# A change to a kernel

A Trainium2 kernel in raw Bass for eight cores. Each change is traced through the code before it is run; then its result is given, and at the end why.

## The inputs

From the reference program:

~~~python
D_MODEL = 1024
BATCH = 8
SEQ = 4096
DEPTH = 1
GRID_W = 64
CTX_LEN = 256
EPS = 1e-6
LRU_WIDTH = 1280
LRU_BLOCKS = 8
LRU_BLOCK_DIM = LRU_WIDTH // LRU_BLOCKS
LRU_C = 8.0
CONV_WIDTH = 4
CONV_LEFT = 2
HEAD_DIM = 128
N_HEADS = D_MODEL // HEAD_DIM
N_KV_HEADS = 2
GROUP = N_HEADS // N_KV_HEADS
ATTN_WIDTH = N_HEADS * HEAD_DIM
KV_WIDTH = N_KV_HEADS * HEAD_DIM
ROPE_AXIS_DIM = HEAD_DIM // 2
ROPE_THETA = 10000.0
Q_BLOCK = 128
FFN_HIDDEN = ((8 * D_MODEL + 3 * 256 - 1) // (3 * 256)) * 256
IN_WIDTHS = (LRU_WIDTH, LRU_WIDTH, ATTN_WIDTH, KV_WIDTH, KV_WIDTH, D_MODEL, D_MODEL)
IN_COLS = 2 * LRU_WIDTH + ATTN_WIDTH + 2 * KV_WIDTH + 2 * D_MODEL
kernel_name = 'hybrid_rglru_gqa_dit_block'
def setup_inputs(seed: int = 0) -> dict:
    key = jax.random.key(seed)
    ks = jax.random.split(key, 24)
    def nrm(k, shape, scale):
        return jax.random.normal(k, shape, jnp.float32) * scale
    u = jax.random.uniform(ks[10], (DEPTH, 2, LRU_WIDTH), jnp.float32, minval=0.9, maxval=0.999)
    p = u ** (1.0 / LRU_C)
    lam = jnp.log(p) - jnp.log1p(-p)
    return {
        'x': nrm(ks[0], (BATCH, SEQ, D_MODEL), 1.0),
        'c': nrm(ks[1], (BATCH, D_MODEL), 1.0),
        'ctx': nrm(ks[2], (BATCH, CTX_LEN, D_MODEL), 1.0),
        'c_ctx': nrm(ks[3], (D_MODEL,), 1.0),
        'w_mod': nrm(ks[4], (DEPTH, D_MODEL, 6 * D_MODEL), 0.5 * D_MODEL ** -0.5),
        'b_mod': nrm(ks[5], (DEPTH, 6 * D_MODEL), 0.01),
        'norm_mix': 1.0 + nrm(ks[6], (DEPTH, D_MODEL), 0.02),
        'w_in': nrm(ks[7], (DEPTH, D_MODEL, IN_COLS), D_MODEL ** -0.5),
        'conv_w': nrm(ks[8], (DEPTH, CONV_WIDTH, LRU_WIDTH), CONV_WIDTH ** -0.5),
        'conv_b': nrm(ks[9], (DEPTH, LRU_WIDTH), 0.01),
        'lru_wa': nrm(ks[11], (DEPTH, 2, LRU_BLOCKS, LRU_BLOCK_DIM, LRU_BLOCK_DIM), LRU_BLOCK_DIM ** -0.5),
        'lru_ba': nrm(ks[12], (DEPTH, 2, LRU_WIDTH), 0.01),
        'lru_wx': nrm(ks[13], (DEPTH, 2, LRU_BLOCKS, LRU_BLOCK_DIM, LRU_BLOCK_DIM), LRU_BLOCK_DIM ** -0.5),
        'lru_bx': nrm(ks[14], (DEPTH, 2, LRU_WIDTH), 0.01),
        'lru_lambda': lam,
        'q_norm': 1.0 + nrm(ks[15], (DEPTH, HEAD_DIM), 0.02),
        'k_norm': 1.0 + nrm(ks[16], (DEPTH, HEAD_DIM), 0.02),
        'w_out_lru': nrm(ks[17], (DEPTH, LRU_WIDTH, D_MODEL), LRU_WIDTH ** -0.5),
        'w_out_attn': nrm(ks[18], (DEPTH, ATTN_WIDTH, D_MODEL), ATTN_WIDTH ** -0.5),
        'w_out': nrm(ks[19], (DEPTH, D_MODEL, D_MODEL), D_MODEL ** -0.5),
        'norm_ffn': 1.0 + nrm(ks[20], (DEPTH, D_MODEL), 0.02),
        'w_ffn_in': nrm(ks[21], (DEPTH, D_MODEL, 2 * FFN_HIDDEN), D_MODEL ** -0.5),
        'w_ffn_out': nrm(ks[22], (DEPTH, FFN_HIDDEN, D_MODEL), FFN_HIDDEN ** -0.5),
    }
~~~

## The kernel

This version passes the check below. Parts that the changes do not touch are left out, as marked.

~~~python
from contextlib import ExitStack
import numpy as np
import ml_dtypes
import concourse.bass as bass
import concourse.mybir as mybir
from concourse.ap import AP
from concourse.bass_utils import run_bass_kernel_spmd
F32 = mybir.dt.float32
BF16 = mybir.dt.bfloat16
AF = mybir.ActivationFunctionType
ALU = mybir.AluOpType
CE = ("pe", "act", "dve", "pool")
ALLE = ("pe", "act", "dve", "pool", "sp")
D = 1024
L = 4096
NCTX = 256
T = NCTX + L
LW = 1280
HID = 2816
EPS = 1e-6
NP = 196
WIN = 456
NWIN = 9
def hpush(h, x):
    h.append(x)
    i = len(h) - 1
    while i > 0:
        p = (i - 1) // 2
        if h[p] <= h[i]:
            break
        h[p], h[i] = h[i], h[p]
        i = p
# ... lines 33 to 52 left out
    def __init__(self):
        self.w = None
        self.rs = []
# ... lines 56 to 58 left out
ISSUE = {"sp": 0.34, "act": 0.12, "pool": 0.56}
SETS = {}
class Sched:
    QSEMS = {"sp": (0, 48), "pool": (48, 16), "act": (64, 12)}
    def __init__(self, n_dma_sems=76):
        self.ops = []
        self.nd = n_dma_sems
        self.seg = 0
        self.cand = None
        self.epoch = 0
    def add(self, eng, fn, reads=(), writes=(), dma=False, dur=0.1, lat=0.2, tset=None):
# ... lines 70 to 72 left out
        op.dma = dma
# ... lines 74 to 104 left out
    def schedule(self):
        ops = self.ops
# ... lines 107 to 123 left out
        order = []
        def release(op):
            if op.epoch is not None and op.epoch > cur_epoch[0]:
                held.setdefault(op.epoch, []).append(op)
                return
            hpush(pend[op.eng], (op.ready, op.prio))
# ... lines 130 to 133 left out
        while n < len(ops):
# ... lines 135 to 150 left out
            if not av:
                while pe_ and pe_[0][0] <= s:
                    hpush(av, hpop(pe_)[1])
            op = ops[hpop(av)]
            op.start = s
            if op.dma:
# ... lines 157 to 183 left out
    def _wait(self, eng, d, waits):
        key, val = d.sig
        kn = self.known[eng]
        if kn.get(key, 0) >= val:
            return
        waits.append((key, val))
        if key[0] == "c":
            d.signal = True
        for k, v in d.clock.items():
            if kn.get(k, 0) < v:
                kn[k] = v
    def finalize(self, order):
# ... lines 196 to 230 left out
        fin = Op()
        fin.eng = "sp"
        fin.fn = None
        fin.dma = False
        fin.signal = False
        fin.waits = []
        for d in dma_last:
            if d is not None:
                self._wait("sp", d, fin.waits)
        self.streams["sp"].append(fin)
    def emit(self, nc):
        self.schedule()
# ... lines 243 to 254 left out
        with ExitStack() as st:
            sems = {}
            for e in CE:
                sems[("c", e)] = st.enter_context(nc.semaphore("s_" + e))
            for i in range(self.nd):
                sems[("d", i)] = st.enter_context(nc.semaphore("s_d%d" % i))
            block = st.enter_context(nc.Block())
            def run(ename, eobj):
                for op in self.streams[ename]:
                    for key, v in op.waits:
                        val = valmap[key[1]][v] if key[0] == "c" else v
                        eobj.wait_ge(sems[key], val)
                    if op.fn is None:
                        continue
                    ins = op.fn(eobj)
                    if op.dma:
                        ins.then_inc(sems[op.sig[0]], 16)
                    elif op.signal:
                        ins.then_inc(sems[op.sig[0]], 1)
            @block.sync
            def _(e):
                run("sp", e)
            @block.tensor
            def _(e):
                run("pe", e)
            @block.scalar
            def _(e):
                run("act", e)
            @block.vector
            def _(e):
                run("dve", e)
            @block.gpsimd
            def _(e):
                run("pool", e)
class Arena:
    def __init__(self, nc, base=17408, limit=229376):
        self.nc = nc
        self.cur = base
        self.limit = limit
        self.n = 0
        self.peak = base
        self.recs = []
        self.ghost = []
    def alloc(self, shape, dtype, name="t"):
# ... lines 299 to 307 left out
        ghost = []
        for (a, b, regs) in self.recs:
            if a < off + nbytes and off < b:
                for r in regs:
                    if r.w is not None:
                        ghost.append(r.w)
                    ghost.extend(r.rs)
        self.ghost = ghost
        self.span = (off, off + nbytes)
        self.off = off
        return self.nc.alloc_sbuf_tensor_at("%s_%d" % (name, self.n), list(shape), dtype, offset=off)
    def own(self, regs):
        self.recs.append((self.span[0], self.span[1], list(regs)))
        for r in regs:
            r.rs = r.rs + self.ghost
    def buf(self, shape, dtype, name="t"):
        b = TB(self.alloc(shape, dtype, name))
        self.own([b.r])
        return b
    def mark(self):
        return self.cur
    def reset(self, m):
        self.cur = m
class TB:
    __slots__ = ("t", "r")
    def __init__(self, t):
        self.t = t
        self.r = Reg()
class Rot:
    def __init__(self, items):
        self.items = items
        self.i = 0
    def next(self):
        it = self.items[self.i]
        self.i = (self.i + 1) % len(self.items)
        return it
def rev_ap(ap2d):
    apl = [list(x) for x in ap2d.ap]
    n = apl[-1][1]
    st = apl[-1][0]
    apl[-1] = [-st, n]
    return AP(ap2d.tensor, ap2d.offset + (n - 1) * st, apl)
def build_nc(debug=False):
    nc = bass.Bass("TRN2", target_bir_lowering=False)
    def din(name, shape, dt=F32):
        return nc.dram_tensor(name, list(shape), dt, kind="ExternalInput").ap()
    ctxT_d = din("ctxT", [D, NCTX])
    pp_d = din("pp", [128, NP])
    wmod_d = din("w_mod", [D, 6 * D])
    win_d = din("w_in", [48, 128, 1024])
    wv_d = din("w_v", [128, 2048])
    wg_d = din("wg", [10, 2, 128, 1280])
    wol_d = din("w_out_lru", [8, 128, 1280])
# ... lines 361 to 368 left out
    out_d = nc.dram_tensor("outT", [D, L], F32, kind="ExternalOutput").ap()
    kind = "ExternalOutput" if debug else "Internal"
    def dscr(name, shape, dt):
        return nc.dram_tensor(name, list(shape), dt, kind=kind).ap()
# ... lines 373 to 380 left out
    RD_d = dscr("RD", [8, 8, 512], F32)
    rXC = [[Reg() for _ in range(NWIN + 1)] for _ in range(10)]
    rXCB = [[Reg() for _ in range(NWIN + 1)] for _ in range(10)]
    rQ = [[Reg() for _ in range(8)] for _ in range(8)]
    rT = [[Reg() for _ in range(4)] for _ in range(16)]
    rKT = [[Reg() for _ in range(9)] for _ in range(2)]
    rV = [Reg() for _ in range(34)]
    rZ = [[Reg() for _ in range(4)] for _ in range(10)]
    rRD = [Reg() for _ in range(8)]
    S = Sched()
    ar = Arena(nc)
    ps2 = [nc.alloc_psum_tensor("psq%d" % i, [128, 1024], F32) for i in range(4)]
# ... lines 393 to 396 left out
    def fsz(a):
        n = 1
        for s in a.shape[1:]:
            n *= s
        return n
    def dma(q, out, in_, reads=(), writes=(), **kw):
        n = 1
        for s in out.shape:
            n *= s
        nb = n * (4 if in_.dtype == F32 else 2)
        return S.add(q, lambda e: e.dma_start(out=out, in_=in_, **kw), reads, writes, dma=True, dur=nb / 230e3, lat=2.2)
    TSET = {AF.Exp: frozenset("EN"), AF.Tanh: frozenset("EG"), AF.Ln: frozenset("N"), AF.Sqrt: frozenset("S"),
            AF.Gelu_apprx_tanh: frozenset("G")}
    def act(out, in_, func, reads=(), writes=(), **kw):
        nap = sum(1 for k in ("scale", "bias") if k in kw and not isinstance(kw[k], (int, float)))
        return S.add("act", lambda e: e.activation(out=out, in_=in_, func=func, **kw), reads, writes,
                     dur=0.17 + 0.000833 * fsz(out) + 0.09 * nap, lat=0.25, tset=TSET.get(func))
    def mm(out, lhsT, rhs, start, stop, reads=(), writes=()):
        n = fsz(out)
        if rhs.dtype == F32:
            d = max(0.36, 0.0013 * n)
        else:
            d = max(0.065, 0.14 if n == 256 else 0.000418 * n)
        return S.add("pe", lambda e: e.matmul(out, lhsT=lhsT, rhs=rhs, start=start, stop=stop), reads, writes, dur=d, lat=0.3)
    def edur(eng, n, c):
        return 0.1 + n * (2.5e-3 if eng == "pool" else c)
    def tt(eng, out, in0, in1, op, reads=(), writes=()):
        return S.add(eng, lambda e: e.tensor_tensor(out=out, in0=in0, in1=in1, op=op), reads, writes,
                     dur=edur(eng, fsz(out), 1.13e-3))
    def ts1(eng, out, in0, s1, op, reads=(), writes=()):
        return S.add(eng, lambda e: e.tensor_single_scalar(out=out, in_=in0, scalar=s1, op=op), reads, writes,
                     dur=edur(eng, fsz(out), 1.05e-3))
    def stt(out, in0, scalar, in1, op0, op1, reads=(), writes=()):
        return S.add("dve", lambda e: e.scalar_tensor_tensor(out=out, in0=in0, scalar=scalar, in1=in1, op0=op0, op1=op1), reads, writes,
                     dur=edur("dve", fsz(out), 1.15e-3))
    def recip(out, in_, reads=(), writes=()):
        return S.add("dve", lambda e: e.reciprocal(out=out, in_=in_), reads, writes, dur=0.1 + 6.4e-3 * fsz(out))
    def scan(out, d0, d1, initial, reads=(), writes=()):
        return S.add("dve", lambda e: e.tensor_tensor_scan(out=out, data0=d0, data1=d1, initial=initial, op0=ALU.mult, op1=ALU.add),
                     reads, writes, dur=0.1 + 2.12e-3 * fsz(out))
    def memset(eng, ap_, val, writes=()):
        return S.add(eng, lambda e: e.memset(ap_, val), (), writes, dur=0.15)
    def cast(eng, out, in_, reads=(), writes=()):
        if eng == "act":
            return act(out, in_, AF.Copy, reads, writes)
        return S.add(eng, lambda e: e.tensor_copy(out=out, in_=in_), reads, writes,
                     dur=0.1 + fsz(out) * (1.1e-3 if eng == "pool" else 0.7e-3))
    cst = ar.buf([128, 128], F32, "cst")
    ident = cst.t[:, 0:128]
# ... lines 446 to 449 left out
    modC = ar.buf([128, 48], F32, "modC")
    cols = ar.buf([128, 24], F32, "cols")
    lc = ar.buf([128, 80], F32, "lc")
    dma("sp", cst.t[:, :], cst_d[:, :], writes=[cst.r])
    dma("sp", pp.t[:, :], pp_d[:, :], writes=[pp.r])
    memset("pool", onesb.t[:, :], 1.0, writes=[onesb.r])
    memset("pool", onesf.t[:, :], 1.0, writes=[onesf.r])
    blk64 = ar.buf([128, 128], BF16, "blk64")
    memset("dve", blk64.t[:, :], 0.0, writes=[blk64.r])
# ... lines 459 to 461 left out
    gh = ar.buf([128, 16], F32, "gh")
    memset("pool", sel8.t[:, :, :], 0.0, writes=[sel8.r])
    for h in range(8):
        memset("pool", sel8.t[:, h, h:h + 1], 1.0, writes=[sel8.r])
    sc2 = ar.buf([128, 8, 2], F32, "sc2")
    mrow = ar.buf([2, 256], F32, "mrow")
    persist_mark = ar.mark()
    wtiles_of_block = []
    def wtile(name, src_d, idx, n):
        dst = dscr("%s%d" % (name, idx), [128, n], BF16)
        wtiles_of_block.append((src_d[idx, :, :], dst, n, Reg()))
    for oc in range(8):
        wtile("WOL", wol_d, oc, 1280)
    for oc in range(8):
        wtile("WOA", woa_d, oc, 1024)
    for oc in range(8):
        wtile("WO", wo_d, oc, 1024)
    for c in range(22):
        wtile("WFI", wfi_d, c, 2048)
    for hf in range(16):
        wtile("WFO", wfo_d, hf, 1408)
    hL = ar.alloc([128, 8, L], BF16, "hL")
    hL_off = ar.off
    rH = [Reg() for _ in range(9)]
    ar.own(rH[1:])
    hT_mark = ar.mark()
    hC = ar.alloc([128, 8, NCTX], BF16, "hC")
    ar.own(rH[0:1])
    def hT(kc, col, n):
        if col < NCTX:
            return hC[:, kc, col:col + n]
        return hL[:, kc, col - NCTX:col - NCTX + n]
    xt0 = ar.buf([128, 8, 256], F32, "xt0")
    xt = ar.buf([128, 8, 512], F32, "xt")
    sqh = ar.buf([128, 4, 512], F32, "sqh")
    ssum = ar.buf([128, 512], F32, "ssum")
    rs = ar.buf([128, 512], F32, "rs")
    rs0 = ar.buf([128, 256], F32, "rs0")
    wuR = [Reg() for _ in range(10)]
    wu = ar.alloc([128, 10, 1024], BF16, "wu")
    ar.own(wuR)
    wq = ar.alloc([128, 12, 1024], BF16, "wq")
    wqR = [Reg() for _ in range(12)]
    ar.own(wqR)
    wq_off = ar.off
    cosb = ar.buf([128, 512], F32, "cosb")
    sinb = ar.buf([128, 512], F32, "sinb")
    xoR = Rot([ar.buf([128, WIN], F32, "xo") for _ in range(4)])
    xbR = Rot([ar.buf([128, WIN], BF16, "xb") for _ in range(3)])
    qsqR = Rot([ar.buf([128, 512], BF16, "qsq") for _ in range(4)])
    rrR = Rot([ar.buf([128, 512], F32, "rr") for _ in range(2)])
    qaR = Rot([ar.buf([128, 512], F32, "qa") for _ in range(4)])
    tqs = []
    for i in range(8):
        tqs.append(ar.buf([128, 512], F32, "tq"))
        if i == 0:
            tq_off = ar.off
    tR = Rot(tqs)
    qoR = Rot([ar.buf([128, 512], BF16, "qo") for _ in range(4)])
    voR = Rot([ar.buf([128, 256], BF16, "vo") for _ in range(2)])
    wms = [(nc.alloc_sbuf_tensor_at("wm%d" % i, [128, 8, 256], F32, offset=hL_off + i * 8192), [Reg()]) for i in range(8)]
    th = ar.buf([128, 16], F32, "th")
    spl = ar.buf([128, 20], F32, "spl")
    psU = Rot([ps[0], ps[1], ps[2]])
    psQ = Rot([ps[3], ps[4], ps[5], ps[6]])
    psS = ps[7]
    cc = pp.t[:, 176:192]
    act(th.t[:, :], cc, AF.Tanh, reads=[pp.r], writes=[th.r], scale=0.5)
    stt(th.t[:, :], th.t[:, :], 1.0, cc, ALU.add, ALU.mult, reads=[th.r, pp.r], writes=[th.r])
    for j in range(2):
        ts1("dve", sc2.t[:, :, j], th.t[:, j * 8:(j + 1) * 8], 0.5, ALU.mult, reads=[th.r], writes=[sc2.r])
    act(spl.t[:, :], pp.t[:, 154:174], AF.Exp, reads=[pp.r], writes=[spl.r], scale=-1.0)
    act(spl.t[:, :], spl.t[:, :], AF.Ln, reads=[spl.r], writes=[spl.r], bias=1.0)
    ts1("dve", lc.t[:, 0:20], spl.t[:, :], -4.0, ALU.mult, reads=[spl.r], writes=[lc.r])
    ts1("dve", lc.t[:, 40:60], pp.t[:, 114:134], 0.5, ALU.mult, reads=[pp.r], writes=[lc.r])
    ts1("dve", lc.t[:, 60:80], pp.t[:, 134:154], 0.5, ALU.mult, reads=[pp.r], writes=[lc.r])
    def mod_load(cc, slots):
        w, regs = slots[cc % len(slots)]
        dma("sp", w[:, :, :], wmod_d[:, cc * 256:(cc + 1) * 256].rearrange("(kc p) n -> p kc n", p=128), writes=regs)
    def mod_mm(cc, slots, rot):
        w, regs = slots[cc % len(slots)]
        p = rot.next()
        for kc in range(8):
            mm(p.t[0:2, 0:256], sc2.t[:, kc, :], w[:, kc, :], kc == 0, kc == 7, reads=regs + [sc2.r], writes=[p.r])
        cast("dve", mrow.t[:, :], p.t[0:2, 0:256], [p.r], [mrow.r])
        for i in range(2):
            mm(p.t[:, 256 + i * 2:258 + i * 2], mrow.t[0:2, i * 128:(i + 1) * 128], ident[0:2, 0:2], True, True,
               reads=[mrow.r, cst.r], writes=[p.r])
        o0 = cc * 2
        p3 = p.t[:, 256:260].rearrange("p (o j) -> p o j", j=2)
        tt("dve", modL.t[:, o0:o0 + 2], p3[:, :, 0], pp.t[:, o0:o0 + 2], ALU.add, reads=[p.r, pp.r], writes=[modL.r])
        tt("dve", modC.t[:, o0:o0 + 2], p3[:, :, 1], pp.t[:, o0:o0 + 2], ALU.add, reads=[p.r, pp.r], writes=[modC.r])
    tiles = [(0, 256)] + [(NCTX + i * 512, 512) for i in range(8)]
    def x_load(ti):
        c0, n = tiles[ti]
        src = ctxT_d if ti == 0 else xT_d[:, c0 - NCTX:c0 - NCTX + 512]
        xt_ = xt0 if ti == 0 else xt
        dma("sp", xt_.t[:, :, 0:n], src.rearrange("(k p) n -> p k n", p=128), writes=[xt_.r])
    def rope_load(ti):
        l0 = tiles[ti][0] - NCTX
        dma("sp", cosb.t[:, :], cos_d[:, l0:l0 + 512], writes=[cosb.r])
        dma("sp", sinb.t[:, :], sin_d[:, l0:l0 + 512], writes=[sinb.r])
    def pro_squares(ti):
        c0, n = tiles[ti]
        xt_ = xt0 if ti == 0 else xt
        for hf in range(2):
            act(sqh.t[:, :, 0:n], xt_.t[:, hf * 4:hf * 4 + 4, 0:n], AF.Square, reads=[xt_.r], writes=[sqh.r])
            tt("pool", sqh.t[:, 0:2, 0:n], sqh.t[:, 0:2, 0:n], sqh.t[:, 2:4, 0:n], ALU.add, reads=[sqh.r], writes=[sqh.r])
            if hf == 0:
                tt("pool", ssum.t[:, 0:n], sqh.t[:, 0, 0:n], sqh.t[:, 1, 0:n], ALU.add, reads=[sqh.r], writes=[ssum.r])
            else:
                tt("pool", sqh.t[:, 0, 0:n], sqh.t[:, 0, 0:n], sqh.t[:, 1, 0:n], ALU.add, reads=[sqh.r], writes=[sqh.r])
                tt("pool", ssum.t[:, 0:n], ssum.t[:, 0:n], sqh.t[:, 0, 0:n], ALU.add, reads=[sqh.r, ssum.r], writes=[ssum.r])
    def pro_rs(ti):
        c0, n = tiles[ti]
        p = psQ.next()
        mm(p.t[:, 0:n], onesf.t[:, :], ssum.t[:, 0:n], True, True, reads=[onesf.r, ssum.r], writes=[p.r])
        rs_ = rs0 if ti == 0 else rs
        act(rs_.t[:, 0:n], p.t[:, 0:n], AF.Ln, reads=[p.r], writes=[rs_.r], scale=1.0 / D, bias=EPS)
        act(rs_.t[:, 0:n], rs_.t[:, 0:n], AF.Exp, reads=[rs_.r], writes=[rs_.r], scale=-0.5)
    def pro_h(ti, kcs):
        c0, n = tiles[ti]
        acol = 8 if ti == 0 else 0
        bmod = modC if ti == 0 else modL
        xt_ = xt0 if ti == 0 else xt
        for kc in kcs:
            rs_ = rs0 if ti == 0 else rs
            tt("dve", xt_.t[:, kc, 0:n], xt_.t[:, kc, 0:n], rs_.t[:, 0:n], ALU.mult, reads=[xt_.r, rs_.r], writes=[xt_.r])
            act(hT(kc, c0, n), xt_.t[:, kc, 0:n], AF.Identity, reads=[xt_.r, cols.r, bmod.r], writes=[rH[ti]],
                scale=cols.t[:, acol + kc:acol + kc + 1], bias=bmod.t[:, kc:kc + 1])
    def inproj(p, w, wr, col, n, hregs):
        for kc in range(8):
            mm(p.t[:, 0:n], w[:, kc * 128:(kc + 1) * 128], hT(kc, col, n), kc == 0, kc == 7,
               reads=[wr] + hregs, writes=[p.r])
    def u_group(m, win):
        if win == NWIN:
            base, lo, hi, w0, w1 = 0, 0, NCTX, 0, NCTX
            hregs = [rH[0]]
            total = NCTX
        else:
            base = NCTX
            lo = win * WIN
            hi = min(lo + WIN, L)
            w0 = max(lo - 2, 0)
            w1 = min(hi + 1, L)
            total = L
            hregs = [rH[1 + t] for t in range(w0 // 512, (w1 - 1) // 512 + 1)]
        n = hi - lo
        p = psU.next()
        inproj(p, wu[:, m, :], wuR[m], base + w0, w1 - w0, hregs)
        xo = xoR.next()
        xb = xbR.next()
        act(xo.t[:, 0:n], p.t[:, lo - w0:lo - w0 + n], AF.Identity, reads=[p.r, pp.r], writes=[xo.r],
            scale=pp.t[:, 84 + m:85 + m], bias=pp.t[:, 104 + m:105 + m])
        for tap, off in ((0, -2), (1, -1), (3, 1)):
            a = max(0, -(lo + off))
            z = n - max(0, hi + off - total)
            wcol = pp.t[:, 64 + tap * 10 + m:65 + tap * 10 + m]
            stt(xo.t[:, a:z], p.t[:, lo + off - w0 + a:lo + off - w0 + z], wcol, xo.t[:, a:z], ALU.mult, ALU.add,
                reads=[p.r, pp.r, xo.r], writes=[xo.r])
        cast("act", xb.t[:, 0:n], xo.t[:, 0:n], reads=[xo.r], writes=[xb.r])
        dma("sp", XC_d[m * 128:(m + 1) * 128, base + lo:base + hi], xo.t[:, 0:n], reads=[xo.r], writes=[rXC[m][win]])
        dma("sp", XCB_d[m * 128:(m + 1) * 128, base + lo:base + hi], xb.t[:, 0:n], reads=[xb.r], writes=[rXCB[m][win]])
    def q_stage1(ti, wi0):
        c0, n = tiles[ti]
        pa = psQ.next()
        pb = psQ.next()
        sq = []
        for k, p in enumerate((pa, pb)):
            inproj(p, wq[:, wi0 + k, :], wqR[wi0 + k], c0, n, [rH[ti]])
            s_ = qsqR.next()
            act(s_.t[:, 0:n], p.t[:, 0:n], AF.Square, reads=[p.r], writes=[s_.r])
            sq.append(s_)
        return pa, pb, sq
    def q_stage2(ti, st, gcol, dst, regs):
        c0, n = tiles[ti]
        pa, pb, sq = st
        for k in range(2):
# ... lines 640 to 644 left out
        if ti == 0:
            for k, p in enumerate((pa, pb)):
                stt(qo[k].t[:, 0:n], p.t[:, 0:n], pp.t[:, gcol + k:gcol + k + 1], rr.t[:, 0:n], ALU.mult, ALU.mult,
                    reads=[p.r, pp.r, rr.r], writes=[qo[k].r])
        else:
            rt = [qaR.next(), qaR.next()]
            for t, tab in zip(rt, (cosb, sinb)):
                tt("pool", t.t[:, :], rr.t[:, :], tab.t[:, :], ALU.mult, reads=[rr.r, tab.r], writes=[t.r])
            t1, t2, t3, t4 = [tR.next() for _ in range(4)]
            for t, k, r in ((t1, 0, 0), (t4, 0, 1), (t2, 1, 1), (t3, 1, 0)):
                p = (pa, pb)[k]
                stt(t.t[:, :], p.t[:, :], pp.t[:, gcol + k:gcol + k + 1], rt[r].t[:, :], ALU.mult, ALU.mult,
                    reads=[p.r, pp.r, rt[r].r], writes=[t.r])
            tt("pool", qo[0].t[:, :], t1.t[:, :], t2.t[:, :], ALU.subtract, reads=[t1.r, t2.r], writes=[qo[0].r])
            tt("pool", qo[1].t[:, :], t3.t[:, :], t4.t[:, :], ALU.add, reads=[t3.r, t4.r], writes=[qo[1].r])
        for k in range(2):
            dma("sp", dst[k], qo[k].t[:, 0:n], reads=[qo[k].r], writes=[regs[k]])
    def v_group(ti, s):
        c0, n = tiles[ti]
        p = psU.next()
        for kc in range(8):
            mm(p.t[:, 0:256], hT(kc, c0 + s * 128, 128), wq[:, 10 + kc // 4, (kc % 4) * 256:(kc % 4) * 256 + 256],
               kc == 0, kc == 7, reads=[rH[ti], wqR[10 + kc // 4]], writes=[p.r])
        vo = voR.next()
        act(vo.t[:, :], p.t[:, 0:256], AF.Copy, reads=[p.r], writes=[vo.r])
        dma("act", V_d[c0 + s * 128:c0 + (s + 1) * 128, :], vo.t[:, :], reads=[vo.r], writes=[rV[c0 // 128 + s]])
    mod_load(0, wms)
    x_load(0)
    mod_load(1, wms)
    x_load(1)
    for c in range(2, 8):
        mod_load(c, wms)
    def wu_load(m, dep):
        dma("pool", wu[:, m, :], win_d[m, :, :], reads=dep, writes=[wuR[m]])
    def wq_load(i):
        dma("pool", wq[:, i, :], win_d[20 + i, :, :], reads=[started], writes=[wqR[i]])
    started = Reg()
    for c in range(8):
        mod_mm(c, wms, psQ)
        if c == 3:
            started.w = S.ops[-1]
    for m in range(3):
        wu_load(m, [started])
    pro_squares(0)
    pro_rs(0)
    pro_squares(1)
    pro_rs(1)
    stt(cols.t[:, 0:8], modL.t[:, 8:16], 1.0, pp.t[:, 48:56], ALU.add, ALU.mult, reads=[modL.r, pp.r], writes=[cols.r])
    stt(cols.t[:, 8:16], modC.t[:, 8:16], 1.0, pp.t[:, 48:56], ALU.add, ALU.mult, reads=[modC.r, pp.r], writes=[cols.r])
    wq_load(8)
    wq_load(9)
    wu_load(3, [started])
    dma("pool", wq[:, 10:12, :], wv_d[:, :].rearrange("p (a n) -> p a n", a=2), reads=[started], writes=[wqR[10], wqR[11]])
    wu_load(4, [started])
    wq_load(0)
    wq_load(1)
    for m in (5, 6, 7):
        wu_load(m, [started])
    wq_load(2)
    wq_load(3)
    wu_load(8, [started])
    wq_load(4)
    wq_load(5)
    wu_load(9, [started])
    wq_load(6)
    wq_load(7)
    for kc in range(8):
        pro_h(0, [kc])
        pro_h(1, [kc])
    wleft = list(wtiles_of_block)
    def w_cast():
        if wleft:
            src, dst, n, reg = wleft.pop(0)
            now = Reg()
            now.w = [o for o in S.ops[-40:] if o.eng == "act" and not o.dma][-1]
            S.add("pool", lambda e: e.dma_start(out=dst, in_=src), [now], [reg], dma=True, dur=n * 128 * 6 / 230e3, lat=2.2)
    for ti in range(1, 9):
        wins = [ti - 1] if ti < 8 else [7, 8]
        us = [("u", m, w) for w in wins for m in range(10)]
        if ti == 1:
            order = [0, 1, 2, ("q", 8), 3, ("v", 0), 4, ("v", 1), ("q", 0), 5, 6, ("v", 2), 7, ("q", 2), 8, ("v", 3), ("q", 4), 9, ("q", 6)]
            jobs = []
            for o in order:
                if isinstance(o, int):
                    jobs += [("u", o, NWIN), ("u", o, 0)]
                else:
                    if o == ("q", 8) or (o[0] == "v" and o[1] < 2):
                        jobs.append(o + (0,))
                    jobs.append(o + (1,))
        else:
            others = [("q", 8, ti), ("v", 0, ti), ("q", 0, ti), ("v", 1, ti), ("q", 2, ti), ("v", 2, ti), ("q", 4, ti), ("v", 3, ti), ("q", 6, ti)]
            jobs = []
            k = 0
            for i, u in enumerate(us):
                jobs.append(u)
                while k < len(others) and (k + 1) * len(us) <= (i + 1) * len(others):
                    jobs.append(others[k])
                    k += 1
            jobs += others[k:]
        rope_load(ti)
        pend = []
        for ji, job in enumerate(jobs):
# ... lines 747 to 750 left out
            else:
                tj = job[2]
                st = q_stage1(tj, job[1])
                if job[1] == 8:
                    dst = [KT_d[k * 128:(k + 1) * 128, tiles[tj][0]:tiles[tj][0] + tiles[tj][1]] for k in range(2)]
                    new = (st, 194, dst, [rKT[0][tj], rKT[1][tj]])
                else:
                    l0 = tiles[tj][0] - NCTX
                    dst = [Q_d[(job[1] + k) * 128:(job[1] + k + 1) * 128, l0:l0 + 512] for k in range(2)]
                    new = (st, 192, dst, [rQ[job[1]][tj - 1], rQ[job[1] + 1][tj - 1]])
# ... lines 761 to 764 left out
            if ti == 1:
                if ji == 5:
                    x_load(2)
                if ji == 11:
                    pro_squares(2)
                if ji == 14:
                    pro_rs(2)
                if 15 <= ji < 23:
                    pro_h(2, [ji - 15])
                if ji == 23:
                    x_load(3)
                if ji == 26:
                    pro_squares(3)
                if ji == 29:
                    pro_rs(3)
            else:
                if ti < 8 and ji < 8:
                    pro_h(ti + 1, [ji])
                if ti < 7:
                    if ji == 8:
                        x_load(ti + 2)
                    if ji == 12:
                        pro_squares(ti + 2)
                    if ji == 16:
                        pro_rs(ti + 2)
            if ji in (3, 9, 15) and ti > 1:
                w_cast()
        for _, tj, new in pend:
# ... lines 793 to 803 left out
    wcR = Rot([ar.buf([128, 256], F32, "wc") for _ in range(2)])
    hfb = [ar.buf([128, 1024], F32, "hf") for _ in range(4)]
    hcx = ar.buf([128, 256], F32, "hcx")
    tmR = Rot([ar.buf([128, 1024], F32, "tmp") for _ in range(4)])
# ... lines 808 to 816 left out
    def srcs(m):
        if m < 8:
            return [(m, 0, 128), (8 + m // 4, 32 * (m % 4), 32)]
        return [(m, 0, 128)] + [((m - 8) * 4 + i, 0, 128) for i in range(4)]
    def wregs(regs, m, c):
        if c == 0:
            return [regs[m][NWIN]]
        lo, hi = (c - 1) * 1024, c * 1024
        return [regs[m][w] for w in range(lo // WIN, min((hi - 1) // WIN, NWIN - 1) + 1)]
# ... lines 826 to 828 left out
    def gw_load(li):
        if li < len(lines):
            m, d = lines[li]
            g_ = gwR.next()
            gws[li] = g_
            if m < 8:
                src = wg_d[m, d, :, :].rearrange("p (g k o) -> p g k o", g=2, k=5)
                for gate in range(2):
                    dma("pool", g_.t[:, gate * 5:gate * 5 + 2, :], src[:, gate, 0:2, :], writes=[g_.r])
            else:
                dma("pool", g_.t[:, :, :], wg_d[m, d, :, :].rearrange("p (k o) -> p k o", k=10), writes=[g_.r])
    kept = {}
    def step_load(upto):
        while ld["n"] < min(upto + 1, len(steps)):
            k = ld["n"]
            li, m, d, c = steps[k]
            c0, n = chunks[c]
            ld["n"] += 1
            if d == 1 and c in (0, 4):
# ... lines 848 to 850 left out
            for (k_, r0, rn) in srcs(m):
                t = xccR.next() if c == 0 else xcR.next()
                dma("sp", t.t[0:rn, 0:n], XCB_d[k_ * 128 + r0:k_ * 128 + r0 + rn, c0:c0 + n], reads=wregs(rXCB, k_, c), writes=[t.r])
                xs.append((t, rn))
            x32 = x32c if c == 0 else x32R.next()
            dma("sp", x32.t[:, 0:n], XC_d[m * 128:(m + 1) * 128, c0:c0 + n], reads=wregs(rXC, m, c), writes=[x32.r])
            got[k] = (xs, x32)
            kept[(m, c)] = got[k]
    def gate_mm(k):
        li, m, d, c = steps[k]
        c0, n = chunks[c]
        xs, x32 = got[k]
        gw = gws[li]
        for gate in range(2):
            for half in range((n + 511) // 512):
                hn = min(512, n - half * 512)
                bank = ps[2 * gate + half]
                for i, (t, rn) in enumerate(xs):
                    mm(bank.t[:, 0:hn], gw.t[0:rn, gate * 5 + i, :], t.t[0:rn, half * 512:half * 512 + hn],
                       i == 0, i == len(xs) - 1, reads=[gw.r, t.r], writes=[bank.r])
# ... lines 871 to 880 left out
    def wt_get(key, idx):
        if key not in wneed:
            slot = wtR[wl["n"] % 3]
            wl["n"] += 1
            dma("pool", slot.t[:, :], win_d[idx, :, :], writes=[slot.r])
            wneed[key] = slot
        return wneed[key]
    def pair_mm(slot, tp):
        pi = psF.next()
        for half in range(2):
            bank = ps[2 * pi + half]
            col = NCTX + tp * 1024 + half * 512
            for kc in range(8):
                mm(bank.t[:, :], slot.t[:, kc * 128:(kc + 1) * 128], hT(kc, col, 512), kc == 0, kc == 7,
                   reads=[slot.r, rH[1 + tp * 2 + half]], writes=[bank.r])
        return pi
    def t_fill():
# ... lines 898 to 904 left out
        def ev():
            to = toR.next()
            act(to.t[:, :], ps2[pi][:, :], AF.Tanh, reads=[ps[2 * pi].r, ps[2 * pi + 1].r], writes=[to.r], scale=0.5)
            dst = TA_d if tq < 8 else TBd_d
            oc = tq % 8
            dma("act", dst[oc * 128:(oc + 1) * 128, tp * 1024:(tp + 1) * 1024], to.t[:, :], reads=[to.r], writes=[rT[tq][tp]])
# ... lines 911 to 914 left out
    def g_fill(m, tp):
        slot = wt_get(("g", m), 10 + m)
        gq.append((m, tp, pair_mm(slot, tp)))
    def g_evict():
        while gq:
            gm, tp, pi = gq.pop(0)
            gg = ggR.next()
            act(gg.t[:, :], ps2[pi][:, :], AF.Gelu_apprx_tanh, reads=[ps[2 * pi].r, ps[2 * pi + 1].r], writes=[gg.r])
            ggs[(gm, tp)] = gg
    def flush_ev():
        while evq:
            evq.pop(0)()
    def step_a(k):
        li, m, d, c = steps[k]
        c0, n = chunks[c]
        ci = d * 10 + m
        ab = acR.next() if c == 0 else aR.next()
# ... lines 932 to 939 left out
    def step_b(k):
        li, m, d, c = steps[k]
        c0, n = chunks[c]
        ci = d * 10 + m
        xs, x32 = got.pop(k)
        ab, wb = aslots[(li, c)], wslots[(li, c)]
        act(ab.t[:, 0:n], ab.t[:, 0:n], AF.Exp, reads=[ab.r, lc.r], writes=[ab.r], scale=lc.t[:, ci:ci + 1], bias=lc.t[:, ci:ci + 1])
        stt(wb.t[:, 0:n], wb.t[:, 0:n], 1.0, x32.t[:, 0:n], ALU.add, ALU.mult, reads=[wb.r, x32.r], writes=[wb.r])
    sqs = {}
    def square(k, eng):
        li, m, d, c = steps[k]
        n = chunks[c][1]
        ab = aslots[(li, c)]
        tmp = tmc if c == 0 else tmR.next()
        if eng == "dve":
            stt(tmp.t[:, 0:n], ab.t[:, 0:n], -1.0, ab.t[:, 0:n], ALU.mult, ALU.mult, reads=[ab.r], writes=[tmp.r])
        else:
            act(tmp.t[:, 0:n], ab.t[:, 0:n], AF.Square, reads=[ab.r], writes=[tmp.r])
        sqs[(li, c)] = (tmp, 0.25 if eng == "dve" else -0.25)
    def window(li):
        m, d = lines[li]
        order = (0, 1, 2, 3, 4) if d == 0 else (0, 4, 3, 2, 1)
        prev = None
        def z_out(c):
            wb = wslots.pop((li, c))
            hf = hfb[c - 1]
            gg = ggs.pop((m, c - 1))
            tt("dve", wb.t[:, :], wb.t[:, :], hf.t[:, :], ALU.add, reads=[wb.r, hf.r], writes=[wb.r])
            tt("dve", gg.t[:, :], wb.t[:, :], gg.t[:, :], ALU.mult, reads=[wb.r, gg.r], writes=[gg.r])
            dma("sp", Z_d[m * 128:(m + 1) * 128, (c - 1) * 1024:c * 1024], gg.t[:, :], reads=[gg.r], writes=[rZ[m][c - 1]])
        for c in order:
            n = chunks[c][1]
# ... lines 972 to 974 left out
            wb = wslots[(li, c)]
            tt("dve", wb.t[:, 0:n], wb.t[:, 0:n], tmp.t[:, 0:n], ALU.mult, reads=[wb.r, tmp.r], writes=[wb.r])
            if d == 0:
                out = hcx if c == 0 else hfb[c - 1]
# ... lines 979 to 1050 left out
    KT = [ar.buf([128, T], BF16, "KT") for _ in range(2)]
    Vt = ar.buf([128, 34, 256], BF16, "Vt")
    allKT = [r for rr in rKT for r in rr]
    for hk in range(2):
        for ab in range(2):
            dma("sp", KT[hk].t[ab * 64:ab * 64 + 64, :], KT_d[ab * 128 + hk * 64:ab * 128 + hk * 64 + 64, :],
                reads=allKT, writes=[KT[hk].r])
        if hk == 0:
            dma("sp", Vt.t[:, :, :], V_d.rearrange("(c p) n -> p c n", p=128), reads=rV, writes=[Vt.r])
    qR = [ar.buf([128, 512], BF16, "qh") for _ in range(4)]
    ptR = Rot([ar.buf([128, 1024], BF16, "pt") for _ in range(4)])
# ... lines 1062 to 1085 left out
    rs = ar.buf([128, 512], F32, "rs")
# ... lines 1087 to 1095 left out
    NW = 6
# ... lines 1097 to 1102 left out
    def dmod(cc):
        if cc < 24:
            mod_mm(cc, dslots, psY)
            if cc + 2 < 24:
                mod_load(cc + 2, dslots)
        else:
            stt(cols.t[:, 16:24], modL.t[:, 32:40], 1.0, pp.t[:, 56:64], ALU.add, ALU.mult, reads=[modL.r, pp.r], writes=[cols.r])
            ts1("dve", gh.t[:, 0:8], modL.t[:, 16:24], 0.5, ALU.mult, reads=[modL.r], writes=[gh.r])
            ts1("dve", gh.t[:, 8:16], modL.t[:, 40:48], 0.5, ALU.mult, reads=[modL.r], writes=[gh.r])
# ... lines 1112 to 1116 left out
    NB = len(wtiles_of_block)
    wst = {"issued": 0, "got": 0, "stored": 0}
    def w_issue():
        k = wst["issued"]
        if k >= len(wseq):
            return
        src, dst, n, reg = wseq[k]
        slot = wring[k % NW]
        dma("sp", slot.t[:, 0:n], dst, reads=[reg], writes=[slot.r])
        wst["issued"] += 1
    def w_prefetch():
        while wst["issued"] < NW - 1:
            w_issue()
    def w_get():
        k = wst["got"]
        wst["got"] += 1
        while wst["issued"] < min(k + NW, len(wseq)):
            w_issue()
        return wring[k % NW]
    SCL = 1.0 / float(np.sqrt(128.0))
    items = [(j, h, pr) for j in range(8) for h in range(8) for pr in range(17)]
    NI = 136
    qn = {"n": 0}
    def q_load(upto):
        while qn["n"] < min(upto + 1, 64):
            n = qn["n"]
            j, h = divmod(n, 8)
            for ab in range(2):
                row = (h // 2) * 256 + ab * 128 + (h % 2) * 64
                dma("sp", qR[n % 4].t[ab * 64:ab * 64 + 64, :], Q_d[row:row + 64, j * 512:(j + 1) * 512],
                    reads=[rQ[(h // 2) * 2 + ab][j]], writes=[qR[n % 4].r])
            qn["n"] += 1
# ... lines 1149 to 1152 left out
    def emit_S(i):
        j, h, pr = items[i]
        if pr == 0:
            q_load(j * 8 + h + 2)
        q = qR[(j * 8 + h) % 4]
        hk = h // 4
        pb = i % 2
        for half in range(2):
            kc = pr * 2 + half
            bank = ps[2 * pb + half]
            mm(bank.t[:, :], KT[hk].t[:, kc * 128:(kc + 1) * 128], q.t[:, :], True, True,
               reads=[KT[hk].r, q.r], writes=[bank.r])
    def den_mm(h, hi, lo):
        p = psY.next()
        mm(p.t[0:8, :], sel8.t[:, h, :], hi.t[:, :], True, False, reads=[sel8.r, hi.r], writes=[p.r])
        mm(p.t[0:8, :], sel8.t[:, h, :], lo.t[:, :], False, True, reads=[sel8.r, lo.r], writes=[p.r])
        if h == 0:
            cast("dve", den8.t[:, :], p.t[0:8, :], [p.r], [den8.r])
        else:
            tt("dve", den8.t[:, :], p.t[0:8, :], den8.t[:, :], ALU.add, reads=[p.r, den8.r], writes=[den8.r])
# ... lines 1173 to 1176 left out
        def rb_load(h):
            rbs[h] = rbR.next()
            dma("pool", rbs[h].t[:, :], RD_d[j, h:h + 1, :].broadcast_to([128, 512]), reads=[rRD[j]], writes=[rbs[h].r])
# ... lines 1180 to 1219 left out
    def flush_copies():
        while late_copy:
            rw, po = late_copy.pop(0)
            cast("dve", rw.t[:, :], po.t[:, :], [po.r], [rw.r])
    def x_item(i):
        if i + 1 < len(items):
            emit_exp(i + 1)
        flush_copies()
        emit_pv(i)
        if i + 2 < len(items):
            emit_S(i + 2)
        if i + 1 == len(items):
            flush_copies()
        while later and (later[0][0] <= i or i + 1 == len(items)):
            later.pop(0)[1]()
    tn = {"n": 0}
    def tab_load(upto):
        while tn["n"] < min(upto + 1, 128):
            n = tn["n"]
            j, k = divmod(n, 16)
            src = TA_d if k < 8 else TBd_d
            oc = k % 8
            tb = taR[n % 3]
            dma("sp", tb.t[:, :], src[oc * 128:(oc + 1) * 128, j * 512:(j + 1) * 512], reads=[rT[k][j // 2]], writes=[tb.r])
            tn["n"] += 1
    ypost = []
    def run_post(i):
        while ypost and ypost[0][0] <= i:
            ypost.pop(0)[1]()
    state = {"i": 0}
    def after(n, fn):
        ypost.append((state["i"] + n, fn))
        ypost.sort(key=lambda e: e[0])
    def group(p, ops):
        n = len(ops)
        for k, (lhsT, rhs, regs) in enumerate(ops):
            mm(p.t[:, :], lhsT, rhs, k == 0, k == n - 1, reads=regs, writes=[p.r])
            yield 1
    def z_load(j):
        if j < 8:
            c0 = j * 512
            dma("sp", zt.t[:, :, :], Z_d[:, c0:c0 + 512].rearrange("(h p) n -> p h n", p=128), reads=[rZ[m][j // 2] for m in range(10)], writes=[zt.r])
    def y_block(j):
        c0 = j * 512
# ... lines 1264 to 1283 left out
        def square(oc):
            if oc == 0:
                act(ssum.t[:, :], x1[oc].t[:, :], AF.Square, reads=[x1[oc].r], writes=[ssum.r])
            else:
                sq = sqR.next()
                act(sq.t[:, :], x1[oc].t[:, :], AF.Square, reads=[x1[oc].r], writes=[sq.r])
                tt("pool", ssum.t[:, :], ssum.t[:, :], sq.t[:, :], ALU.add, reads=[ssum.r, sq.r], writes=[ssum.r])
# ... lines 1291 to 1301 left out
        def lnexp(p=p):
            act(rs.t[:, :], p.t[:, :], AF.Ln, reads=[p.r], writes=[rs.r], scale=1.0 / D, bias=EPS)
            act(rs.t[:, :], rs.t[:, :], AF.Exp, reads=[rs.r], writes=[rs.r], scale=-0.5)
        lnexp()
        yield 6
        def modact(fc, tm):
            act(mt[fc].t[:, :], tm.t[:, :], AF.Identity, reads=[tm.r, cols.r, modL.r], writes=[mt[fc].r],
                scale=cols.t[:, 16 + fc:17 + fc], bias=modL.t[:, 24 + fc:25 + fc])
# ... lines 1310 to 1341 left out
    LAG = 8
    YC = 8 * 18 + 10 + 8 * 8 + 24 + 12 + 24 + 14 + 22 * 16 + 4 + 8 * 22
# ... lines 1344 to 1389 left out
def _col(v):
    v = np.asarray(v, np.float32)
    return np.ascontiguousarray(v.reshape(-1, 128).T)
def _rope_tables():
    rows = L // 64
    row = np.repeat(np.arange(rows, dtype=np.float32), 64)
    col = np.tile(np.arange(64, dtype=np.float32), rows)
    inv_freq = (np.float32(10000.0) ** (-np.arange(0, 64, 2, dtype=np.float32) / np.float32(64))).astype(np.float32)
    ang_r = (row[:, None] * inv_freq[None, :]).astype(np.float32)
    ang_c = (col[:, None] * inv_freq[None, :]).astype(np.float32)
    ang = np.concatenate([ang_r, ang_c, ang_r, ang_c], axis=1)
    return np.ascontiguousarray(np.cos(ang).T), np.ascontiguousarray(np.sin(ang).T)
def _lru_perm():
    main = [160 * n + i for n in range(8) for i in range(128)]
    left = [160 * n + 128 + i for n in range(8) for i in range(32)]
    return np.array(main + left)
def _head_perm():
    x1 = list(range(0, 32)) + list(range(64, 96))
    x2 = list(range(32, 64)) + list(range(96, 128))
    return np.array(x1), np.array(x2)
def _by_out(w):
    k, n = w.shape
    return np.ascontiguousarray(w.reshape(k // 128, 128, n // 128, 128).transpose(2, 1, 0, 3).reshape(n // 128, 128, k))
# ... lines 1413 to 1425 left out
    order = np.concatenate([perm, 1280 + perm] + qcols + [np.arange(3840, 6144)])
# ... lines 1427 to 1476 left out
_NC_CACHE = {}
def kernel(**inputs):
    if "nc" not in _NC_CACHE:
        _NC_CACHE["nc"] = build_nc()
    nc = _NC_CACHE["nc"]
    in_maps = make_in_maps(inputs)
    res = run_bass_kernel_spmd(nc, in_maps, core_ids=list(range(8)))
    out = np.stack([np.asarray(r["outT"], np.float32).T for r in res.results], axis=0)
    return out
~~~

## The check

Each version is built for the chip and then run in the instruction-level simulator with its race detector on. The run must end, and the outputs must be finite and agree with the reference within bounds. A version can fail by a data race, a semaphore race, a deadlock, NaN or inf, wrong values, a read of memory that it has not written, or a refusal by the build. The simulator fills memory that was never written with NaN and refuses most reads of bytes that still belong to an earlier tile.

## Change 1, to the kernel above

~~~diff
--- before.py
+++ after.py
@@ -552,11 +552,12 @@
         tt("dve", modL.t[:, o0:o0 + 2], p3[:, :, 0], pp.t[:, o0:o0 + 2], ALU.add, reads=[p.r, pp.r], writes=[modL.r])
         tt("dve", modC.t[:, o0:o0 + 2], p3[:, :, 1], pp.t[:, o0:o0 + 2], ALU.add, reads=[p.r, pp.r], writes=[modC.r])
     tiles = [(0, 256)] + [(NCTX + i * 512, 512) for i in range(8)]
+    xtR = [[Reg() for _ in range(8)] for _ in range(2)]
     def x_load(ti):
         c0, n = tiles[ti]
         src = ctxT_d if ti == 0 else xT_d[:, c0 - NCTX:c0 - NCTX + 512]
         xt_ = xt0 if ti == 0 else xt
-        dma("sp", xt_.t[:, :, 0:n], src.rearrange("(k p) n -> p k n", p=128), writes=[xt_.r])
+        dma("sp", xt_.t[:, :, 0:n], src.rearrange("(k p) n -> p k n", p=128), writes=xtR[ti == 0])
     def rope_load(ti):
         l0 = tiles[ti][0] - NCTX
         dma("sp", cosb.t[:, :], cos_d[:, l0:l0 + 512], writes=[cosb.r])
@@ -565,7 +566,7 @@
         c0, n = tiles[ti]
         xt_ = xt0 if ti == 0 else xt
         for hf in range(2):
-            act(sqh.t[:, :, 0:n], xt_.t[:, hf * 4:hf * 4 + 4, 0:n], AF.Square, reads=[xt_.r], writes=[sqh.r])
+            act(sqh.t[:, :, 0:n], xt_.t[:, hf * 4:hf * 4 + 4, 0:n], AF.Square, reads=xtR[ti == 0][hf * 4:hf * 4 + 4], writes=[sqh.r])
             tt("pool", sqh.t[:, 0:2, 0:n], sqh.t[:, 0:2, 0:n], sqh.t[:, 2:4, 0:n], ALU.add, reads=[sqh.r], writes=[sqh.r])
             if hf == 0:
                 tt("pool", ssum.t[:, 0:n], sqh.t[:, 0, 0:n], sqh.t[:, 1, 0:n], ALU.add, reads=[sqh.r], writes=[ssum.r])
@@ -579,15 +580,20 @@
         rs_ = rs0 if ti == 0 else rs
         act(rs_.t[:, 0:n], p.t[:, 0:n], AF.Ln, reads=[p.r], writes=[rs_.r], scale=1.0 / D, bias=EPS)
         act(rs_.t[:, 0:n], rs_.t[:, 0:n], AF.Exp, reads=[rs_.r], writes=[rs_.r], scale=-0.5)
+    def xmul(ti, kc):
+        n = tiles[ti][1]
+        xt_ = xt0 if ti == 0 else xt
+        rs_ = rs0 if ti == 0 else rs
+        tt("dve", xt_.t[:, kc, 0:n], xt_.t[:, kc, 0:n], rs_.t[:, 0:n], ALU.mult, reads=[xtR[ti == 0][kc], rs_.r], writes=[xtR[ti == 0][kc]])
     def pro_h(ti, kcs):
         c0, n = tiles[ti]
         acol = 8 if ti == 0 else 0
         bmod = modC if ti == 0 else modL
         xt_ = xt0 if ti == 0 else xt
         for kc in kcs:
-            rs_ = rs0 if ti == 0 else rs
-            tt("dve", xt_.t[:, kc, 0:n], xt_.t[:, kc, 0:n], rs_.t[:, 0:n], ALU.mult, reads=[xt_.r, rs_.r], writes=[xt_.r])
-            act(hT(kc, c0, n), xt_.t[:, kc, 0:n], AF.Identity, reads=[xt_.r, cols.r, bmod.r], writes=[rH[ti]],
+            if ti > 1:
+                xmul(ti, kc)
+            act(hT(kc, c0, n), xt_.t[:, kc, 0:n], AF.Identity, reads=[xtR[ti == 0][kc], cols.r, bmod.r], writes=[rH[ti]],
                 scale=cols.t[:, acol + kc:acol + kc + 1], bias=bmod.t[:, kc:kc + 1])
     def inproj(p, w, wr, col, n, hregs):
         for kc in range(8):
@@ -677,40 +683,47 @@
     def wu_load(m, dep):
         dma("pool", wu[:, m, :], win_d[m, :, :], reads=dep, writes=[wuR[m]])
     def wq_load(i):
-        dma("pool", wq[:, i, :], win_d[20 + i, :, :], reads=[started], writes=[wqR[i]])
+        dma("pool", wq[:, i, :], win_d[20 + i, :, :], reads=[started2], writes=[wqR[i]])
     started = Reg()
+    started2 = Reg()
     for c in range(8):
+        if c == 2:
+            pro_squares(0)
+            started.w = S.ops[-1]
+            pro_squares(1)
+            started2.w = S.ops[-1]
+        if c == 3:
+            pro_rs(0)
+        if c == 4:
+            pro_rs(1)
+            for kc in range(8):
+                xmul(0, kc)
+            for kc in range(8):
+                xmul(1, kc)
         mod_mm(c, wms, psQ)
-        if c == 3:
-            started.w = S.ops[-1]
     for m in range(3):
-        wu_load(m, [started])
-    pro_squares(0)
-    pro_rs(0)
-    pro_squares(1)
-    pro_rs(1)
+        wu_load(m, [started2])
     stt(cols.t[:, 0:8], modL.t[:, 8:16], 1.0, pp.t[:, 48:56], ALU.add, ALU.mult, reads=[modL.r, pp.r], writes=[cols.r])
     stt(cols.t[:, 8:16], modC.t[:, 8:16], 1.0, pp.t[:, 48:56], ALU.add, ALU.mult, reads=[modC.r, pp.r], writes=[cols.r])
     wq_load(8)
     wq_load(9)
-    wu_load(3, [started])
-    dma("pool", wq[:, 10:12, :], wv_d[:, :].rearrange("p (a n) -> p a n", a=2), reads=[started], writes=[wqR[10], wqR[11]])
-    wu_load(4, [started])
+    wu_load(3, [started2])
+    dma("pool", wq[:, 10:12, :], wv_d[:, :].rearrange("p (a n) -> p a n", a=2), reads=[started2], writes=[wqR[10], wqR[11]])
+    wu_load(4, [started2])
     wq_load(0)
     wq_load(1)
     for m in (5, 6, 7):
-        wu_load(m, [started])
+        wu_load(m, [started2])
     wq_load(2)
     wq_load(3)
-    wu_load(8, [started])
+    wu_load(8, [started2])
     wq_load(4)
     wq_load(5)
-    wu_load(9, [started])
+    wu_load(9, [started2])
     wq_load(6)
     wq_load(7)
-    for kc in range(8):
-        pro_h(0, [kc])
-        pro_h(1, [kc])
+    pro_h(0, range(8))
+    pro_h(1, range(8))
     wleft = list(wtiles_of_block)
     def w_cast():
         if wleft:
~~~

### Trace

1. The hunks, in order.
 - `xtR = [[Reg() for _ in range(8)] for _ in range(2)]` adds sixteen Regs; row 0 serves `xt`, row 1 serves `xt0`, via `xtR[ti == 0]`.
 - `x_load` writes these Regs instead of `xt_.r`.
 - `pro_squares` reads four of them per half.
 - `xmul` takes the DVE multiply out of `pro_h`, one Reg per kc. `pro_h` calls it only for `ti > 1`, and its Identity activation reads `xtR[..][kc]`.
 - `started2` is new. The squares, `pro_rs` and `xmul` of tiles 0 and 1 move into the `mod_mm` loop, and the weight loads on the pool queue read `started2`.
 - `pro_h(0, range(8))` now runs whole before `pro_h(1, range(8))`.

2. Indices. `ti == 0` gives True, so row 1 goes with `xt0`. Tiles 1 to 8 give row 0 and `xt`. One `x_load` writes all 8 kc slices and names all 8 Regs. Half 0 of `pro_squares` reads `xt_.t[:, 0:4]` with Regs 0:4, and half 1 reads 4:8 with Regs 4:8. `xmul` and the activation touch slice kc and Reg kc. Names and bytes agree within the tile.

3. Reuse of `xt` between tiles. Is the refill by `x_load(2)`, at ji == 5 of ti == 1, ordered after tile 1? Tile 1's last accesses are the eight Identity reads emitted before the ti loop, each registered on `xtR[0][kc]`. The load writes all eight, so each is a write-after-read. At ti = 4, `pro_h(5)` runs at ji 0..7 and `x_load(6)` at ji 8, with the same Regs. The last is `x_load(8)` at ti = 6, then `pro_squares(8)`, `pro_rs(8)` and, at ti = 7 ji 0..7, `pro_h(8, [ji])`. All of these share row 0, so this chain holds.

4. Is x squared before it is scaled? `pro_squares(0)` and `pro_squares(1)` are emitted at c == 2 and the `xmul` calls at c == 4, on the same Regs, so the DVE writes follow the ACT reads. Is `rs` ready? `pro_rs(0)` comes at c == 3 and `pro_rs(1)` at c == 4 before the calls, and `xmul` reads `rs_.r`. For ti > 1, `pro_h` still calls `xmul` exactly once, so tiles 0 and 1 are not scaled twice.

5. PSUM. `psQ` holds ps[3..6]. c = 0, 1, 2 take 3, 4, 5; `pro_rs(0)` takes 6; c = 3 takes 3; `pro_rs(1)` takes 4; c = 4 takes 5. Every user names the bank's `p.r`, so no two engines meet in a bank unordered through these lines.

6. `wms` lies over `hL`: eight slots of 8192 bytes fill its 64 KiB. Can `pro_h(1)` write `hL` while `mod_mm` still reads a slot? `pro_h(1)` reads `cols.r` and `modL.r`. The `modL` add of c = 7 follows the c = 7 matmuls, and matmuls start and complete in program order. The loop still precedes `pro_h`, so those reads order the write.

7. `started2`: its `.w` is the final pool add of `pro_squares(1)`, set at c == 2, before the first `wu_load`. `wq_load` closes over the name and is first called later. The wu and wq destinations keep their own Regs, so only timing shifts here.

8. Operands: `xmul` is the old DVE `tensor_tensor` with the same SBUF slices and fp32 type. No allocation is added, hence no space question.

9. What went with the removal of `xt_.r`? `ar.buf` does `b = TB(...)` and `self.own([b.r])`, so the arena's record for the bytes of `xt` and `xt0` lists `xt.r` and `xt0.r`. The printed part of `alloc` gathers, for a later buffer overlapping those bytes, `ghost.append(r.w)` and `ghost.extend(r.rs)`, and `own` hands them to the new buffer. In the old code these named the last loads, DVE writes and ACT reads. After the diff no printed line reads or writes `xt.r` or `xt0.r`, and no `ar.own(xtR[...])` is added. The record therefore yields no `xt` accesses at all.

10. Are the bytes reused? `hT_mark` is taken after `hL` and before `hC`. Relative to it, `hC` fills 0..4096 (8*256*2), `xt0` 4096..12288 and `xt` 12288..28672. The scan phase still reads `hL` (`pair_mm` uses `rH[1 + ...]`) and allocates `wcR`, four `hfb` of 4096 bytes, `hcx` and `tmR`. The reset and the first allocations of that phase are in lines left out (793 to 803). The saved `hT_mark` points to reuse starting at `hC`, which would place early scan-phase buffers over `xt0` and `xt`.

11. Could another dependency order such a buffer's first write? The first writers in that phase include `gw_load`, a pool DMA from input `wg_d` with no reads, and `step_load`, whose chunk 0 reads only `rXCB[..][NWIN]`, written during ti == 1. Chunk 1 covers columns 0..1023 and needs windows 0..2, finished around ti = 3. `xt` lives until `pro_h(8)` at ti = 7. Without ghosts nothing printed ties these loads to its last accesses.

12. Does queue position supply the order? `schedule` pushes ops by `(op.ready, op.prio)`, so an op that is ready early may be moved ahead of phase-one work on its queue. It also has an epoch hold, whose setting is left out, as is most of `schedule`. If a hold keeps every scan load behind late stores on sp, the waits of those stores could order it by chance. A pool DMA with no reads has less such cover. The DMA page of the Trainium skill leaves order to completion semaphores, and the dropped ghosts were what produced those waits.

13. Weighing. The tile's internal chains, PSUM, `wms` and scaling hold. The leading fault is the lost arena history of `xt` and `xt0`: a scan-phase load can land in those bytes with nothing ordering it after the DMA, DVE and ACT accesses. The race detector would meet this before any value comparison; corrupted values would be the same fault's second face. The doubt is the unseen placement and epoch hold, which could hide it. The forecast is a data race.

Verdict before the run: it fails with a data race (chance of passing: 25 in 100).

### Result

The version failed with a data race.

~~~text
RaceCondition: Single-core race (core 0)
WRITE(xt0_16_58) without proper synchronization with prior op WRITE(gw_62_112) that updates s_d48 to 16, but this WRITE only waited on s_d48 >= 0. Both are SDMA packets (numbered per (queue, engine) ring, over the whole run, in the order their producers registered them): prior is packets on SWDGE queue 0 (qPoolDynamic) engines 0,1,2,3,4,5,6,7,8,9,10,11,12,13,14,15 (#0 on engine 0); current is packets on HWDGE queue of SP (qSPDynamicHW) engines 0,1,2,3,4,5,6,7,8,9,10,11,12,13,14,15 (#3 on engine 0): different DMA queues, and nothing but a waited semaphore orders packets across queues. Remedy: w [cut]
Prior Instruction I-34787 :  PL DMACopy out=[dt.bfloat16@gw_62_112_set:[[1280, 128], [1, 256]]] in=[dt.float32@wg_set:[[1280, 128], [1, 256]]] queue=qPoolDynamic mode=Copy oob_is_err=True cce_op=AluOpType.bypass single_packet=False ant_dge_precooked=False  update:S[s_d48]+=16
Current Instruction I-252 :  SP DMACopy out=[dt.float32@xt0_16_58_set:[[2048, 128], [256, 8], [1, 256]]] in=[dt.float32@ctxT_set:[[256, 128], [32768, 8], [1, 256]]] queue=qSPDynamicHW mode=Copy oob_is_err=True cce_op=AluOpType.bypass single_packet=False ant_dge_precooked=True  update:S[s_d3]+=16
~~~

## Trying a fix

Steps 9 to 11 found it: `gw_62_112` (I-34787, `s_d48`) got no ghosts from `xt0`, so it stands first on its ring, unordered with `xt0_16_58` (I-252). Own `xtR` at both allocations. Separately, `pro_squares(1)` overwrites `ssum` before `pro_rs(0)` reads it; move that read up. The remedy text is cut.

~~~diff
--- before.py
+++ after.py
@@ -492,6 +492,9 @@
             return hC[:, kc, col:col + n]
         return hL[:, kc, col - NCTX:col - NCTX + n]
+    xtR = [[Reg() for _ in range(8)] for _ in range(2)]
     xt0 = ar.buf([128, 8, 256], F32, "xt0")
+    ar.own(xtR[1])
     xt = ar.buf([128, 8, 512], F32, "xt")
+    ar.own(xtR[0])
     sqh = ar.buf([128, 4, 512], F32, "sqh")
     ssum = ar.buf([128, 512], F32, "ssum")
@@ -553,5 +556,4 @@
         tt("dve", modC.t[:, o0:o0 + 2], p3[:, :, 1], pp.t[:, o0:o0 + 2], ALU.add, reads=[p.r, pp.r], writes=[modC.r])
     tiles = [(0, 256)] + [(NCTX + i * 512, 512) for i in range(8)]
-    xtR = [[Reg() for _ in range(8)] for _ in range(2)]
     def x_load(ti):
         c0, n = tiles[ti]
@@ -691,8 +693,7 @@
             pro_squares(0)
             started.w = S.ops[-1]
+            pro_rs(0)
             pro_squares(1)
             started2.w = S.ops[-1]
-        if c == 3:
-            pro_rs(0)
         if c == 4:
             pro_rs(1)
~~~

Each `own` records the span just allocated, so later buffers over `xt0` or `xt` inherit the last multiplies and Identity reads of all eight slices. No byte moves. With `pro_rs(0)` before `pro_squares(1)`, the context tile gets its own sum, and `ssum.r` orders the overwrite. The `psQ` rotation shifts by one use, still through `p.r`. The remaining risk is a left-out line that names the old Regs or depends on the schedule. Chance of passing: 88 in 100.

The patched version passed the check.

The pass bears out the arena records: the race is gone, and the `own` calls cure it by restoring the lost history. No run tested the `pro_rs(0)` move alone, and the patched version was not run on a chip. `psQ` does not shift onward: `pro_rs(0)` and c = 2 trade ps[5] and ps[6]. Tile 1's first `ssum` write waits for `pro_rs(0)` again, as in the kernel above.

## Why change 1 failed

Order in this kernel follows Regs, and between a buffer that the arena allocates and earlier ones on the same bytes it follows the Regs in the arena's records. Before the change `xt_.r` was such a Reg. The Trainium skill's DMA page likewise leaves order between DMAs to a waited semaphore. The fault is real on a chip too: either load may land last, leaving gate weights or context wrong (not run).

The second rule: a Reg keeps conflicting accesses in the order of emission, so a reader emitted after an overwrite gets the new data. The old code emitted `pro_rs(0)` before `pro_squares(1)`. In the failing version the context tile was normalized by tile 1's sums, with no race for a detector to report. This rests on the code; no run showed it.

The trace in hindsight. The forecast of a data race was right. Steps 9 to 11 decided it.

Step 4 asks "Is `rs` ready?" but not whose sum `pro_rs(0)` reads: `pro_squares(1)`, at c == 2, has already overwritten `ssum`. So step 13's claim that "scaling" holds is false.

Step 9, "these named the last loads": `r.w` holds one writer, and the last writer on `xt_.r` was the DVE multiply in `pro_h`.

Step 11, "chunk 0 reads only `rXCB[..][NWIN]`": the `x32` load also reads `rXC[m][NWIN]`.

Steps 10 and 12 rested on left-out lines. The result settles both for `xt0`: its bytes are reused by a `gw` buffer, and no epoch hold keeps that load behind phase one. For `xt` the message names no pair, so that half is likely, not shown by a run.

To carry over. When a change replaces a buffer's Reg with finer ones, check that the allocator's reuse records list the new Regs; otherwise a later buffer over the same bytes inherits no ordering, and a load without reads can be scheduled before the first use. When calls are moved as well, check that each shared scratch buffer is still read before its next overwrite.
